# A change to a kernel

A Trainium2 kernel in raw Bass. Each change is traced through the code before it is run; then its result is given, and at the end why.

## The inputs

From the reference program:

~~~python
D_MODEL = 1024
BATCH = 1
SEQ = 4096
DEPTH = 1
HEAD_DIM = 64
ROT_DIM = HEAD_DIM // 4
ROPE_THETA = 500000.0
BLOCK = 128
N_MEM = 256
D_MIX = D_MODEL
C_HEADS = 4
C_W = C_HEADS * HEAD_DIM
A_Q_HEADS = (D_MIX - C_W) // (2 * HEAD_DIM)
A_KV_HEADS = 2
A_GROUP = A_Q_HEADS // A_KV_HEADS
A_W = A_Q_HEADS * HEAD_DIM
A_KV_W = A_KV_HEADS * HEAD_DIM
A_WINDOW = 128
B_HEADS = A_Q_HEADS
B_W = B_HEADS * HEAD_DIM
B_CONFIGS = ((128, 1), (512, 4), (2048, 16))
RMS_EPS = 1e-6
IN_WIDTHS = (A_W, A_KV_W, A_KV_W, A_W,
             B_W, B_W, B_W, B_W,
             C_W, C_W)
D_IN = sum(IN_WIDTHS)
IN_SPLITS = tuple(int(s) for s in np.cumsum(IN_WIDTHS)[:-1])
kernel_name = "hybrid_swa_sink_dilated_memxattn_layer"
_drawn_inputs = setup_inputs
def setup_inputs(seed: int = 0) -> dict:
    key = jax.random.key(seed)
    ks = jax.random.split(key, 10)
    f32 = jnp.float32
    x = jax.random.normal(ks[0], (BATCH, SEQ, D_MODEL), f32)
    mem = jax.random.normal(ks[1], (BATCH, N_MEM, D_MODEL), f32)
    pre_norm = 1.0 + 0.02 * jax.random.normal(ks[2], (DEPTH, D_MODEL), f32)
    w_in = jax.random.normal(ks[3], (DEPTH, D_MODEL, D_IN), f32) * D_MODEL ** -0.5
    sink_a = 0.5 * jax.random.normal(ks[4], (DEPTH, A_Q_HEADS), f32)
    mem_norm = 1.0 + 0.02 * jax.random.normal(ks[5], (DEPTH, D_MODEL), f32)
    w_mem_kv = jax.random.normal(ks[6], (DEPTH, D_MODEL, 2 * C_W), f32) * D_MODEL ** -0.5
    w_out = jax.random.normal(ks[7], (DEPTH, D_MIX, D_MODEL), f32) * D_MIX ** -0.5
    post_norm = 1.0 + 0.02 * jax.random.normal(ks[8], (DEPTH, D_MODEL), f32)
    return {"x": x, "mem": mem, "pre_norm": pre_norm, "w_in": w_in,
            "sink_a": sink_a, "mem_norm": mem_norm, "w_mem_kv": w_mem_kv,
            "w_out": w_out, "post_norm": post_norm}
def setup_inputs(seed=0):
    import zlib
    import numpy as np
    out = dict(_drawn_inputs(seed))
    spreads = {}
    factors = {'sink_a': 8.0, 'mem_norm': 5.989, 'post_norm': 4.222}
    for name, (base, spread) in spreads.items():
        noise = np.random.default_rng([zlib.crc32(name.encode()), seed]).standard_normal(out[name].shape)
        drawn = base * np.exp(spread * noise) if base else spread * noise
        out[name] = __import__('jax').numpy.asarray(drawn.astype(out[name].dtype))
    for name, factor in factors.items():
        out[name] = (out[name] * factor).astype(out[name].dtype)
    return out
~~~

## The kernel

This version passes the check below. Parts that the changes do not touch are left out, as marked.

~~~python
import itertools
from collections import namedtuple
from contextlib import ExitStack
import concourse.bass as bass
from concourse import mybir
F32 = mybir.dt.float32
F32R = mybir.dt.float32r
ALU = mybir.AluOpType
ACT = mybir.ActivationFunctionType
P = 128
D = 1024
KD = D // P
SEQ = 4096
NMEM = 256
HD = 64
CHUNK = 512
HALF = SEQ // 2
NCH = HALF // CHUNK
# ... lines 19 to 22 left out
PAIRS = (("G", 0), ("V", 0), ("R", 0), ("G", 1), ("P", 0), ("V", 1), ("P", 1), ("P", 2), ("L", 0), ("G", 2), ("C", 0), ("G", 3))
V_TILES = (4, 14, 15, 16)
GATE_TILES = (5, 6, 7, 17, 18, 19, 22, 23)
MEM_TILES = (20, 21)
QK_ROWS = 1536
# ... lines 28 to 34 stand in the diff
    with ExitStack() as ctx:
        sb = lambda n, s, d=F32: ctx.enter_context(nc.sbuf_tensor("p_" + n, s, d))
        sem = lambda n: ctx.enter_context(nc.semaphore("p_" + n))
# ... lines 38 to 40 left out
        KH = KD // 2
        NJ = 7
        NP = len(PAIRS)
# ... lines 44 to 72 left out
        ps_t = ctx.enter_context(nc.psum_tensor("p_ps_t", [P, 2, CHUNK], F32))
# ... lines 74 to 79 left out
        mem = m_all[:, 0:2 * D].rearrange("p (t d) -> p t d", d=D)
# ... lines 81 to 105 left out
        def number(g, j):
            return NJ * g + (FIRST.index(j) if g == 0 else j)
# ... lines 108 to 131 left out
        V_NO = numbers(lambda g, n, block: n if kind_of(g) == "V" else None)
# ... lines 133 to 188 left out
        def slots(body, first=0):
# ... lines 190 to 203 left out
        with nc.Block() as block:
# ... lines 205 to 705 left out
            def _(pe):
# ... lines 707 to 711 left out
                def turn(n, src, dst, done):
                    for k in range(KD):
                        last = nc.tensor.transpose(dst[:, k // 4, (k % 4) * P:(k % 4 + 1) * P], src[:, k * P:(k + 1) * P], ident[:])
# ... lines 715 to 720 left out
                def product(g, j):
# ... lines 722 to 737 left out
                    for k in range(KH):
# ... lines 739 to 741 left out
                        last = nc.tensor.matmul(bank, lo, u_hi[j][:, k, :], start=False, stop=k == KH - 1, skip_group_check=True)
                    last.then_inc(multiplied, 1)
                def turn_v(g, block):
# ... lines 745 to 751 left out
                    if n >= 2:
                        of = next(key for key, value in V_NO.items() if value == n - 2)
# ... lines 754 to 758 left out
                    for t in range(CHUNK // P):
                        last = nc.tensor.transpose(ps_t[:, n % 2, t * P:(t + 1) * P], src[:, t * P:(t + 1) * P], ident[:])
# ... lines 761 to 802 left out
            def _(pool):
                for g in range(-1, 3 * NP):
# ... lines 805 to 833 left out
                    nc.gpsimd.tensor_tensor(s4, a12, s2, ALU.subtract).then_inc(w_added, 1)
# ... lines 835 to 837 left out
                for made_, n, of in ((1, 0, spare[:]), (2, 2, w_out[:, 0:KH, CHUNK:]), (3, 1, spare[:]), (4, 3, w_out[:, KH:, 0:CHUNK])):
                    pool.wait_ge(ahead.w_made, made_)
                    pool.dma_start(sc["w_sums"][n * P:(n + 1) * P, :].rearrange("p (k n) -> p k n", n=CHUNK), of).then_inc(
# ... lines 841 to 851 left out
                for part, place in (("qk_hi", early.q[0:HD, 0, :]), ("qk_lo", early.q[HD:P, 0, :])):
                    pool.dma_start(place.bitcast(F32), sc[part][rows["q"], 0:HALF]).then_inc(early.q_loaded, 16)
                for n, (part, k) in enumerate((("qk_hi", early.k_hi), ("qk_lo", early.k_lo))):
# ... lines 855 to 858 left out
                    for s in range(2):
                        for at in (0, HD):
                            place = by_residue(k[at:at + HD, :])[:, :, s * P:(s + 1) * P]
                            src = sc[part][rows["k"], s * HALF:(s + 1) * HALF].rearrange("p (r a) -> p r a", a=P)
                            pool.dma_start(place.bitcast(F32), src).then_inc(early.k_loaded[s], 16)
                pool.wait_ge(multiplied, NJ * (G - 1) + 2)
                pool.dma_start(early.consts.ident, io["ident"]).then_inc(early.consts_loaded, 16)
                pool.dma_start(early.consts.sel, io["sel"]).then_inc(early.consts_loaded, 16)
                pool.dma_start(early.consts.sink[:, 0, :], io["sink"].broadcast_to([P, 6])).then_inc(early.consts_loaded, 16)
# ... lines 868 to 881 left out
def named(**things):
    return namedtuple("Named", list(things))(**things)
class Unit:
    def __init__(self, kind, q, k, keys, tiles, out, column):
        self.kind = kind
        self.q, self.k, self.keys = q, k, keys
        self.tiles, self.out, self.column = tiles, out, column
def units_of(kind, s):
    def far(r):
        return Unit("r16", r, r, 256 if s else 128, [("v16", 0, r), ("v16", 1, r)][0 if s else 0:2 if s else 1], r % 4, r)
# ... lines 892 to 898 stand in the diff
        n = 16 * s + b
        tiles = [("v1", m // 16, m % 16) for m in (n - 1, n) if m >= 0]
        return Unit("r1", b, n, P * len(tiles), tiles, b % 4, (32 if kind == "B" else 0) + b)
    groups = []
    if kind == "B":
        for g in range(2):
            groups.append([far(r + 8 * half) for r in range(4 * g, 4 * g + 4) for half in range(2)])
# ... lines 906 to 913 left out
    place, at = {"r16": lambda: (0, u.q), "r4": lambda: (1, 4 * u.q[1] + u.q[0]),
                 "r1": lambda: (2 if s is None else 1 + s, u.q), "mem": lambda: (s, u.q)}[u.kind]()
# ... lines 916 to 927 left out
    if u.kind in ("r16", "mem"):
# ... lines 929 to 933 left out
def head_group(nc, io, sc, kind, buf, ctx, prev):
# ... lines 935 to 938 left out
    q_row = {"A": QA, "B": QB, "C": QC}[kind]
    y_row = {"A": 0, "B": 384, "C": 768}[kind]
    PLANS = [units_of(kind, s) for s in range(2)]
    FLAT = [[u for g in plan for u in g] for plan in PLANS]
    NU = len(FLAT[0])
    NP = NU // 2
    NG = len(PLANS[0])
# ... lines 946 to 952 stand in the diff
    bank_of = []
    at = 0
# ... lines 955 to 963 left out
    sem = lambda n: ctx.enter_context(nc.semaphore(kind + "_" + n))
    q, k_hi, k_lo, v, pT, ident = buf.q, buf.k_hi, buf.k_lo, buf.v, buf.pT, buf.ident
# ... lines 966 to 985 stand in the diff
    gate_loaded = [sem(f"y_free_gate_loaded{b}") for b in range(2)]
    y_stored = [sem("y_stored0"), buf.last_stored if kind == "C" else sem("y_stored1")]
    mask_loaded = sem("mask_loaded") if prev else None
    scores_ready, max_ready, sums_ready = sem("scores_ready"), sem("max_ready"), sem("sums_ready")
    weighted, turned, turned_copied = sem("weighted"), sem("turned"), sem("turned_copied")
# ... lines 991 to 1002 stand in the diff
    def number(phase):
        return phase[0] * 2 + phase[1]
# ... lines 1005 to 1007 left out
    def loads(sp):
        def load_q(h, s):
# ... lines 1010 to 1014 left out
            if kind == "C":
# ... lines 1016 to 1023 left out
                place, done = n % 3, q_loaded[s]
            else:
# ... lines 1026 to 1035 left out
                place, done = 0, q_loaded
            sp.dma_start(q[0:HD, place, :].bitcast(F32), sc["qk_hi"][rows, cols]).then_inc(done, 16)
            sp.dma_start(q[HD:P, place, :].bitcast(F32), sc["qk_lo"][rows, cols]).then_inc(done, 16)
        def load_k(h, s, parts=("hi", "lo")):
            hi_place, lo_place, row, done = k_hi, k_lo, KB + h * HD, k_loaded[0][s]
# ... lines 1041 to 1051 left out
            for of in parts:
                part, place = (sc["qk_" + of], hi_place if of == "hi" else lo_place)
                for half in range(2):
                    dst, src = place[half * HD:(half + 1) * HD, :], part[bass.ds(row, HD), cols]
                    sp.dma_start(by_residue(dst)[:, :, s * P:(s + 1) * P].bitcast(F32),
                                 src.rearrange("p (r a) -> p r a", a=P)).then_inc(done, 16)
        def load_v(h, s, orders=kinds_v):
            last = NP if s else EARLY
            if kind == "B":
                last = {"v16": 8, "v4": 20 if s else EARLY, "v1": NP if s else EARLY}[orders[-1]]
# ... lines 1062 to 1066 left out
            for n in orders:
                rows = sc[n][s * HALF:(s + 1) * HALF, bass.ds(col, HD)]
                done = far_v_loaded[s] if n == "v16" else v_loaded[s]
# ... lines 1070 to 1097 left out
        for p, first in ((0, 1), (1, 10)) if n == 0 else ((n + 1, 2),):
# ... lines 1099 to 1112 left out
    def tensor_parts(pe):
        def scores(phase, slot):
            h, s = phase
            n = number(phase) * NP + slot
            if slot == 0:
# ... lines 1118 to 1122 left out
                elif isinstance(p, int) and p == 0:
                    pe.wait_ge(buf.early.q_loaded, 32)
                else:
                    pe.wait_ge(q_loaded, 32 * p)
                if kind == "A":
                    pe.wait_ge(k_loaded[h // 3][s], 64)
                elif kind == "C":
                    pe.wait_ge(k_loaded[0][0], 64)
                elif isinstance(h, int) and h == 0:
                    pe.wait_ge(buf.early.k_loaded[s], 64)
                else:
                    pe.wait_ge(k_loaded[0][s], 64 * h)
# ... lines 1135 to 1142 left out
            if prev and isinstance(h, int) and h + s == 0 and slot < NS:
                if slot < prev.NS:
                    pe.wait_ge(prev.max_ready, prev.TOTAL - prev.NS + 1 + slot)
                if slot == 3 and prev.kind == "B":
                    pe.wait_ge(prev.coef_ready, prev.phases)
            ge(pe, max_ready, n - NS + 1)
            keys_hi, keys_lo = later_keys if kind == "A" and h >= 3 else (k_hi, k_lo)
            if kind == "C":
                keys_hi, keys_lo = (k[:, h * NMEM:(h + 1) * NMEM] for k in (k_hi, k_lo))
            for j in range(2):
                u = FLAT[s][2 * slot + j]
                out = ps_s[:, slot % NS, j, 2 * P - u.keys:]
                w = queries_of(q, u, {"B": None, "A": s, "C": number(phase) % 3}[kind])
# ... lines 1156 to 1178 stand in the diff
            if e == 0:
                if kind == "C":
                    pe.wait_ge(v_loaded[0], 16 * heads)
# ... lines 1182 to 1189 left out
            first = 2 * e in first_of
# ... lines 1191 to 1198 left out
            for at in range(2):
                for j in range(2):
# ... lines 1201 to 1205 left out
                    tile += 2 * h if kind == "C" else 0
                    last = nc.tensor.matmul(place_of(ps_o[j * HD:(j + 1) * HD, bank % 2, :], u),
# ... lines 1208 to 1210 left out
            last.then_inc(values_done, 1)
        def turn(phase, e):
# ... lines 1213 to 1218 left out
            for j in range(2):
                u = FLAT[s][2 * e + j]
                for at in range(2 - len(u.tiles), 2):
# ... lines 1222 to 1228 stand in the diff
            dve.wait_ge(coef_ready, 1)
        C1 = 1 if kind == "A" else 0
        def scores(phase, slot):
            h, s = phase
            p = number(phase)
# ... lines 1234 to 1241 left out
            for j in range(2):
                u = FLAT[s][2 * slot + j]
                a = 2 * P - u.keys
                start = sink[:, 1, h:h + 1] if kind == "A" else 3e38
# ... lines 1246 to 1252 stand in the diff
            if (slot, place) == (1, 0):
# ... lines 1254 to 1332 stand in the diff
                last = nc.vector.tensor_scalar(place, place, coef[:, s, u.column:u.column + 1], None, ALU.mult)
            last.then_inc(weighted, 1)
        def copy_queries(phase, slot):
            p = number(phase)
# ... lines 1337 to 1344 left out
        def finish(phase, d):
            if last_of.get(d, -1) >= MERGED:
                finish_bank(phase, d, last_of[d] - MERGED)
        def finish_rest(phase, d):
# ... lines 1349 to 1351 left out
        def add_far(c, g):
            bank = ps_o[:, (MERGED + c) % 2, :].rearrange("p (u r a) -> p u r a", u=4, a=32)
            far = y16.rearrange("p (u r) a -> p u r a", u=2)
            whole = summed.rearrange("p u (r a) -> p u r a", a=32)
            rows = slice(g * HD, (g + 1) * HD)
            for of in range(2):
                last = nc.vector.tensor_tensor(
# ... lines 1359 to 1361 left out
        def finish_bank(phase, d, c):
# ... lines 1363 to 1378 left out
            else:
                nc.vector.tensor_tensor(by, bank, by, ALU.mult).then_inc(bank_read, 1)
        def gated(phase, d):
            if kind != "B" or last_of.get(d, -1) < MERGED:
                return
            h, s = phase
            c = last_of[d] - MERGED
# ... lines 1386 to 1392 stand in the diff
            p = number(phase)
            act.wait_ge(max_ready, p * NP + slot + 1)
            for j in range(2):
# ... lines 1396 to 1412 stand in the diff
            p = number(phase)
            act.wait_ge(turned, p * NP + e + 1)
            if prev and isinstance(p, int) and p == 0 and e < 4:
# ... lines 1416 to 1433 left out
        def copy_queries(phase, slot):
# ... lines 1435 to 1443 left out
                act.wait_ge(q_loaded, 32 * p)
            by = by_residue(q[:, 0, :])
            to = q[:, 1, i * CHUNK:(i + 1) * CHUNK].rearrange("p (b i a) -> p b i a", i=4, a=8)
# ... lines 1447 to 1458 stand in the diff
        sp.dma_start(ahead.yT[:, b, k:k + 4, :], sc["y"][k * P:(k + 4) * P, bass.ts(i, n)].rearrange(
            "(k p) n -> p k n", p=P)).then_inc(ahead.y_loaded[b], 16)
def attend_stage(nc, io, sc, early, probs, ahead):
    with ExitStack() as ctx:
        sb = lambda n, shape, d=F32: ctx.enter_context(nc.sbuf_tensor("a_" + n, shape, d))
        NU = B_UNITS
        sb("early_places", [P, 3 * HALF + 2 * SEQ + FIXED])
        buf = named(
            early=early, last_stored=ahead.last_stored,
            q=early.q,
            k_hi=early.k_hi, k_lo=early.k_lo,
            v={n: sb(n, [P, 2, 16, HD]) for n in ("v16", "v4", "v1")},
# ... lines 1471 to 1481 stand in the diff
        CONSTS = 16 * (3 + len(MASKS))
        groups = []
        for kind in "BAC":
            groups.append(head_group(nc, io, sc, kind, buf, ctx, groups[-1] if groups else None))
        def slots_of(a, c, b, d):
            if not c:
                return [named(new=[v], pair=None, before=None, two_before=None, three_before=None,
# ... lines 1489 to 1505 left out
        def tensor_round(a, c, b, d):
            for i, slot in enumerate(slots_of(a, c, b, d)):
                for v in slot.new:
                    a.parts.scores(a.phase, v)
                if slot.pair:
# ... lines 1511 to 1517 stand in the diff
        def vector_round(a, c, b, d):
            for i, slot in enumerate(slots_of(a, c, b, d)):
                if c:
                    c.parts.exchange(c.phase, i, 0)
# ... lines 1522 to 1530 left out
                if slot.three_before:
                    x, e = slot.three_before
                    x.parts.finish(x.phase, e)
                if slot.four_before:
                    x, e = slot.four_before
                    x.parts.finish_rest(x.phase, e)
                if slot.five_before:
                    x, e = slot.five_before
# ... lines 1539 to 1544 stand in the diff
                    c.parts.exchange(c.phase, i)
                if slot.pair:
                    x, e = slot.pair
                    x.parts.copy(x.phase, e)
                if slot.three_before:
                    x, e = slot.three_before
                    x.parts.keep(x.phase, e)
                for v in slot.new:
# ... lines 1553 to 1558 stand in the diff
                parts = parts_of(g)
                for h, s in itertools.product(range(g.heads), range(2)):
                    a = named(g=g, parts=parts, phase=(h, s))
                    round_(a, c, b, d)
                    c, b, d = a, c, b
            round_(None, c, b, d)
        with nc.Block() as block:
            @block.sync
            def _(sp):
                for b in range(4):
                    sp.wait_ge(early.a_stored[b], early.stored[b])
                B, A, C = (g.loads(sp) for g in groups)
# ... lines 1571 to 1637 left out
                sp.dma_start(ahead.gain, io["post_gain"].broadcast_to([P, D])).then_inc(ahead.gain_loaded, 16)
# ... lines 1639 to 1649 left out
            def _(dve):
# ... lines 1651 to 1654 left out
                nc.vector.tensor_tensor(ahead.w0_lo, ahead.b11, ahead.w0_hi.bitcast(F32),
                                        ALU.subtract).then_inc(ahead.w_lo_ready, 1)
# ... lines 1657 to 1664 left out
            def _(pool):
                B, A, C = groups
                half = KD // 2
                def load_sum(n):
                    pool.wait_ge(A.scores_ready, 6 * A.NP)
                    pool.dma_start(ahead.w_sums[n], sc["w_sums"][n * P:(n + 1) * P, :].rearrange(
                        "p (k n) -> p k n", n=CHUNK)).then_inc(ahead.w_sums_moved, 16)
                def load_w(n):
                    pool.wait_ge(B.done_sem, B.phases * NC)
# ... lines 1674 to 1679 stand in the diff
                for n in range(3):
                    pool.wait_ge(C.done_sem, (1 + n) * NC)
# ... lines 1682 to 1685 left out
                pool.wait_ge(C.y_stored[0], 32 * C.heads)
def finish_stage(nc, io, sc, out, ahead):
    with ExitStack() as ctx:
        sb = lambda n, s, d=F32: ctx.enter_context(nc.sbuf_tensor("f_" + n, s, d))
        sem = lambda n: ctx.enter_context(nc.semaphore("f_" + n))
        TW, KH = 256, KD // 2
# ... lines 1692 to 1723 left out
        def w_low(dve, j):
# ... lines 1725 to 1728 left out
            nc.vector.tensor_tensor(w_lo[:, AT_LO[j] * KH:AT_LO[j] * KH + n, :], w_parts[j][:, 0:n, :],
                              w_hi[:, AT_HI[j]:AT_HI[j] + n, :].bitcast(F32), ALU.subtract).then_inc(w_lo_ready, 1)
# ... lines 1731 to 1760 left out
        with nc.Block() as block:
# ... lines 1762 to 1783 left out
            def _(act):
# ... lines 1785 to 1789 left out
                def part(i, b, j):
                    first = isinstance(i, int) and i == 0
# ... lines 1792 to 1845 left out
            def _(dve):
                def low(i, b, j):
# ... lines 1848 to 1887 left out
                def pair(i, b, more):
# ... lines 1889 to 1897 left out
                    nc.vector.tensor_tensor(o[:, b, 0, CHUNK:], v[:, b, :], ps[:, b, 2, :], ALU.add).then_inc(upper_ready, 1)
                    norm(i, b, 0)
                    dve.wait_ge(multiplied, NM * i + 7)
                    nc.vector.tensor_tensor(o[:, b, 1, 0:CHUNK], v[:, b, :], ps[:, b, 3, :], ALU.add).then_inc(lower_ready, 1)
# ... lines 1902 to 1923 left out
            def _(pe):
                def pair(i, b):
                    for n, j in enumerate(order(i)):
# ... lines 1927 to 1934 left out
                        for k in range(KH):
                            nc.tensor.matmul(bank, y_hi[:, j, k, :], w_hi_at(j, k), start=j < 4 and k == 0, stop=False, skip_group_check=True)
                            nc.tensor.matmul(bank, y_hi[:, j, k, :], w_lo_at(j, k), start=False, stop=False, skip_group_check=True)
                            last = nc.tensor.matmul(bank, y_lo[:, j, k, :], w_hi_at(j, k), start=False, stop=k == KH - 1,
                                                    skip_group_check=True)
                        last.then_inc(multiplied, 1)
# ... lines 1941 to 1945 left out
def build(nc, io, out):
    scratch = lambda n, s, d=F32: nc.dram_tensor("scratch_" + n, s, d, kind="Internal").ap()
    sc = {
        "qk_hi": scratch("qk_hi", [QK_ROWS, SEQ]), "qk_lo": scratch("qk_lo", [QK_ROWS, SEQ]), "w_s": scratch("w_s", [len(PAIRS), 4, P, CHUNK]),
# ... lines 1950 to 1955 stand in the diff
        with ExitStack() as places:
            places.enter_context(nc.sbuf_tensor("probs0", [P, 2 * SEQ], F32))
# ... lines 1958 to 1961 left out
            k_hi, k_lo = (places.enter_context(nc.sbuf_tensor(n, [P, SEQ], F32R)) for n in ("k_hi", "k_lo"))
            fixed = places.enter_context(nc.sbuf_tensor("fixed", [P, FIXED], F32))
            places.enter_context(nc.sbuf_tensor("far_and_middle_values", [P, SEQ], F32))
            w0_hi = places.enter_context(nc.sbuf_tensor("w0_hi", [P, KD // 2, CHUNK], F32R))
        with ExitStack() as places:
            places.enter_context(nc.sbuf_tensor("probs_and_q", [P, 3 * SEQ * 2 + 3 * HALF], F32))
            w_sums = [places.enter_context(nc.sbuf_tensor(f"w_sum{n}", [P, KD // 2, CHUNK], F32)) for n in range(1, 5)]
        at = list(itertools.accumulate([P] + [2 * P] * len(MASKS) + [SEL]))
        consts = named(ident=fixed[:, 0:P], masks={kind: fixed[:, at[i]:at[i + 1]] for i, kind in enumerate(MASKS)},
                       sel=fixed[:, at[3]:at[4]], sink=fixed[:, at[4]:at[4] + 12].rearrange("p (a n) -> p a n", a=2))
        early = named(later_keys=later_keys, consts=consts, consts_loaded=sem("consts_loaded"), q=q, k_hi=k_hi, k_lo=k_lo, q_loaded=sem("q_loaded"), q_copied=sem("q_copied"), k_loaded=[sem(f"k_loaded{s}") for s in range(2)],
                      a_stored=[sem(f"a_stored{b}") for b in range(4)], stored=[])
        sem = lambda n: ctx.enter_context(nc.semaphore("f_" + n))
        differences = named(w_loaded=sem("w_loaded"), w_made=sem("w_made"), w_sums_moved=sem("w_sums_moved"))
        project_stage(nc, io, sc, early, differences)
        probs = ctx.enter_context(nc.sbuf_tensor("probs", [P, 2, B_UNITS, 2 * P], F32))
# ... lines 1978 to 2001 left out
    half, row, a = np.arange(2)[:, None, None], np.arange(16)[None, :, None], np.arange(P)[None, None, :]
# ... lines 2003 to 2005 left out
def constants():
    import numpy as np
    rot = HD // 4
    inv = (np.float32(500000.0) ** (-np.arange(0, rot, 2, dtype=np.float32) / np.float32(rot))).astype(np.float32)
# ... lines 2010 to 2015 left out
    p = np.arange(P)
# ... lines 2017 to 2019 left out
    def mask(q, k, inclusive):
        q, k = q[:, None], k[None, :]
# ... lines 2022 to 2029 stand in the diff
            "sel": sel, "ident": np.eye(P, dtype=np.float32)}
def channels(kind, n):
    def group(part, heads):
        first = [h * HD if h < 8 else 1024 + (h - 8) * HD for h in heads]
        return [f + 16 * part + r for f in first for r in range(16)]
# ... lines 2035 to 2040 left out
    if kind == "P":
        parts = ((1, 0), (2, 0), (3, 0), (1, 1), (2, 1), (3, 1))[2 * n:2 * n + 2]
        return [group(part, range(8 * i, 8 * i + 8)) for part, i in parts]
    return [tile({"C": MEM_TILES, "V": V_TILES, "G": GATE_TILES}[kind][2 * n + t]) for t in range(2)]
# ... lines 2045 to 2065 left out
~~~

## The check

Each version is built for the chip and then run in the instruction-level simulator with its race detector on. The run must end, and the outputs must be finite and agree with the reference within bounds. A version can fail by a data race, a semaphore race, a deadlock, NaN or inf, wrong values, a read of memory that it has not written, or a refusal by the build. The simulator fills memory that was never written with NaN and refuses most reads of bytes that still belong to an earlier tile.

## Change 1, to the kernel above

~~~diff
--- before.py
+++ after.py
@@ -28,7 +28,7 @@
 QA, KA, QB, KB, QC = 0, 384, 512, 896, 1280
 B_UNITS = 48
 MASKS = ("B16", "B4", "B1")
-SEL = 28 + NCH * P
+SEL = 24
 FIXED = 12 * P
 SWAP = [*range(8, 16), *range(8), *range(24, 32), *range(16, 24)]
 def project_stage(nc, io, sc, early, ahead):
@@ -892,7 +892,7 @@
     def middle(c, r):
         n = NCH * s + c
         tiles = [("v4", m // NCH, (m % NCH) * 4 + r) for m in (n - 1, n) if m >= 0]
-        return Unit("r4", (c, r), (n, r), P * len(tiles), tiles, r, 16 + 4 * c + r)
+        return Unit("r4", (c, r), (n, r), P * len(tiles), tiles, r, 16 + 4 * r + c)
     def near(b):
         if kind == "C":
             return Unit("mem", b, 0, 2 * P, [("v1", 0, 0), ("v1", 0, 1)], b % 4, b)
@@ -946,7 +946,7 @@
     EARLY = 13 if kind == "B" else 1
     COPIES = {"B": 4, "A": 4, "C": 0}[kind]
     NS = 3 if kind == "B" else 4
-    TAIL = 18 if kind == "B" else 4
+    TAIL = 14 if kind == "B" else 4
     kinds_v = {"A": ["v1"], "B": ["v16", "v4", "v1"], "C": ["v1"]}[kind]
     last_of = {}
     first_of = {}
@@ -966,20 +966,19 @@
     if kind == "C":
         k_hi, k_lo = (buf.v["v4"][:, i, :, :].rearrange("p t n -> p (t n)").bitcast(F32R) for i in range(2))
         v = {"v1": v["v16"]}
-    probs, stat, coef, work = (buf.probs[:, :, B_UNITS - NU:, :], buf.stat[:, :, :, 0:NU], buf.coef[:, :, 0:NU],
+    probs, stat, coef, work = (buf.probs[:, :, B_UNITS - NU:, :], buf.stat, buf.coef[:, :, 0:NU],
                                buf.work[:, :, 0:NU])
     sink, sel, moved = buf.sink, buf.sel, buf.moved
     masks = {"A": {"r1": buf.masks["B16"]}, "C": {"mem": buf.masks["B4"]},
              "B": {"r16": buf.masks["B16"], "r4": buf.masks["B4"], "r1": buf.masks["B1"]}}[kind]
-    gate, picked = buf.gate, buf.picked
+    gate, middles = buf.gate, buf.middles
     y16, summed = buf.probs[:, 0, 0:8, 0:P], buf.probs[:, 0, 8:12, 0:P]
-    sel16, col16, col4 = sel[:, 0:8], sel[:, 8:24], sel[:, 24:28]
-    group4 = sel[:, 28:].rearrange("p (b n) -> p b n", n=P)
+    sel16, col16 = sel[:, 0:8], sel[:, 8:24]
     ps_s, ps_t, ps_o, ps_x = buf.ps_s, buf.ps_t, buf.ps_o, buf.ps_s[:, 3, :, :].rearrange("p a n -> p (a n)")
     q_loaded = [sem(f"q_loaded{s}") for s in range(2)] if kind == "C" else sem("q_loaded")
     q_copied = buf.early.q_copied if kind == "B" else sem("q_copied") if kind == "A" else None
     natural_copied = sem("natural_copied") if kind == "B" else None
-    k_loaded = [[sem(f"k_loaded{i}{s}") for s in range(2)] for i in range(2)]
+    k_loaded = [[sem(f"k_loaded{i}{s}") for s in range({"A": 2, "B": 2 - 2 * i, "C": 1 - i}[kind])] for i in range(2)]
     later_keys = buf.early.later_keys
     v_loaded = [sem(f"v_loaded{s}") for s in range(2)]
     far_v_loaded = [sem(f"far_v_loaded{s}") for s in range(2)] if kind == "B" else None
@@ -991,12 +990,21 @@
     values_done = sem("values_done")
     bank_read = sem("bank_read")
     coef_ready = sem("coef_ready")
-    step, exps_ready = sem("step"), sem("exps_ready")
+    step, exps_ready = (sem("step"), sem("exps_ready")) if kind != "C" else (None, None)
     if kind == "B":
         kept, y_ready, shifted = sem("kept"), sem("y_ready"), sem("shifted")
         spread, gathered, spread_back, gathered_back = sem("spread"), sem("gathered"), sem("spread_back"), sem("gathered_back")
+        weights_ready, middle_stored, middle_loaded, middle_back = (sem(n) for n in (
+            "weights_ready", "middle_stored", "middle_loaded", "middle_back"))
     done_sem = y_ready if kind == "B" else bank_read
-    DVE_STEPS = 8 if kind == "B" else 1
+    DVE_STEPS = 5
+    def stat_of(s, x, u):
+        n = {"r16": lambda: 16 * x + u.q, "r4": lambda: 32 + 8 * u.q[1] + 4 * x + u.q[0],
+             "r1": lambda: (64 if kind == "B" else 0) + 16 * x + u.q, "mem": lambda: 16 * x + u.q}[u.kind]()
+        return stat[:, s, n:n + 1]
+    def near_stat(s, x):
+        first = (64 if kind == "B" else 0) + 16 * x
+        return stat[:, s, first:first + 16]
     def stored_half(of, h, s, g):
         at = s * HALF + g * HALF // 2
         return of[bass.ds(y_row + h * HD, HD), at:at + HALF // 2]
@@ -1156,23 +1164,16 @@
                 nc.tensor.matmul(out, w, keys_of(keys_hi, u), start=True, stop=False)
                 last = nc.tensor.matmul(out, w, keys_of(keys_lo, u), start=False, stop=True)
             last.then_inc(scores_ready, 1)
-        def exchange(phase, slot):
-            p, s = number(phase), phase[1]
-            if kind == "B" and slot == 4:
-                pe.wait_ge(spread, p + 1)
+        def gather(phase, slot):
+            if kind == "B" and slot == 11:
+                pe.wait_ge(spread, number(phase) + 1)
                 for x in range(2):
-                    nc.tensor.matmul(ps_x[:, 16 * x:16 * x + 16], moved[:, x, :], col16, start=True, stop=True)
-                for b in range(NCH):
-                    last = nc.tensor.matmul(ps_x[:, 128 + 32 * b:160 + 32 * b].rearrange("p (x n) -> p x n", x=2), group4[:, b, :],
-                                            stat[:, s, :, 16:32], start=True, stop=True)
+                    last = nc.tensor.matmul(ps_x[:, 16 * x:16 * x + 16], moved[:, x, :], col16, start=True, stop=True)
                 last.then_inc(gathered, 1)
-            if kind == "B" and slot == 13:
-                pe.wait_ge(spread_back, p + 1)
-                nc.tensor.matmul(ps_x[:, 64:80], moved[:, 2, :], col16, start=True, stop=True)
-                for r in range(NCH):
-                    last = nc.tensor.matmul(ps_x[:, 256 + 16 * r:272 + 16 * r], group4[:, r, :], work[:, 7, 16:32],
-                                            start=True, stop=True)
-                last.then_inc(gathered_back, 1)
+        def give_back(phase, slot):
+            if kind == "B" and slot == 7:
+                pe.wait_ge(spread_back, number(phase) + 1)
+                nc.tensor.matmul(ps_x[:, 64:80], moved[:, 2, :], col16, start=True, stop=True).then_inc(gathered_back, 1)
         def times_values(phase, e):
             h, s = phase
             p = number(phase)
@@ -1222,7 +1223,7 @@
                     last = nc.tensor.transpose(ps_t[:, e % 2, j, at * P:(at + 1) * P],
                                                probs[:, s, 2 * e + j, at * P:(at + 1) * P], ident[:])
             last.then_inc(turned, 1)
-        return named(scores=scores, exchange=exchange, turn=turn, times_values=times_values)
+        return named(scores=scores, gather=gather, give_back=give_back, turn=turn, times_values=times_values)
     def vector_parts(dve):
         if kind == "A":
             nc.vector.tensor_scalar(sink[:, 1, :], sink[:, 0, :], -1.0, None, ALU.mult).then_inc(coef_ready, 1)
@@ -1246,7 +1247,7 @@
                 last = nc.vector.tensor_tensor_reduce(
                     out=probs[:, s, 2 * slot + j, a:], in0=ps_s[:, slot % NS, j, a:], in1=masks[u.kind][:, a:],
                     scale=-SCALE, scalar=start, op0=ALU.add, op1=ALU.min,
-                    accum_out=stat[:, s, 0, u.column:u.column + 1])
+                    accum_out=stat_of(s, 0, u))
             last.then_inc(max_ready, 1)
         def inverse(phase, slot, place):
             p, s = number(phase), phase[1]
@@ -1254,79 +1255,71 @@
                 dve.wait_ge(sums_ready, p * NP + NP)
                 if kind == "A":
                     dve.wait_ge(exps_ready, p + 1)
-                    nc.vector.tensor_tensor(work[:, 1, :], work[:, 0, :], stat[:, s, 1, :], ALU.add).then_inc(step, 1)
+                    nc.vector.tensor_tensor(work[:, 1, :], work[:, 0, :], near_stat(s, 1), ALU.add).then_inc(step, 1)
                     dve.wait_ge(step, p + 1)
-                nc.vector.reciprocal(coef[:, s, :], work[:, 1, :] if kind == "A" else stat[:, s, 1, :]).then_inc(coef_ready, 1)
+                nc.vector.reciprocal(coef[:, s, :], work[:, 1, :] if kind == "A" else near_stat(s, 1)).then_inc(coef_ready, 1)
         def exchange(phase, slot, place):
             p, s = number(phase), phase[1]
             at = (slot, place)
             done = p * DVE_STEPS
-            m1 = stat[:, s, 0, 32:48]
-            x = ps_x[:, 0:64].rearrange("p (a x n) -> p a x n", a=2, x=2)
+            far = ps_x[:, 0:32].rearrange("p (x b) -> p x b", x=2)
+            middle = middles.rearrange("p (b x c) -> p x c b", x=2, c=NCH)
+            by_chunk = lambda of: of.rearrange("p (c b) -> p c b", b=NCH)
             low, ex, inv = work[:, 1, 0:16], work[:, 3, :], work[:, 6, 0:16]
             if at == (1, 2):
+                dve.wait_ge(gathered, p + 1)
+                nc.vector.tensor_tensor(work[:, 0, 0:16], far[:, 0, :], near_stat(s, 0), ALU.min).then_inc(step, 1)
+            if at == (2, 0):
+                dve.wait_ge(step, done + 1)
+                dve.wait_ge(middle_loaded, 64 * p + 64)
+                nc.vector.tensor_tensor(by_chunk(low), middle[:, 0, :, :], by_chunk(work[:, 0, 0:16]), ALU.min).then_inc(step, 1)
+            if at == (2, 1):
+                dve.wait_ge(step, done + 2)
+                nc.vector.tensor_tensor(work[:, 2, 0:16], low, far[:, 0, :], ALU.subtract)
+                nc.vector.tensor_tensor(by_chunk(work[:, 2, 16:32]), by_chunk(low), middle[:, 0, :, :], ALU.subtract)
+                nc.vector.tensor_tensor(work[:, 2, 32:48], low, near_stat(s, 0), ALU.subtract).then_inc(shifted, 1)
+            if at == (4, 0):
+                dve.wait_ge(exps_ready, p + 1)
                 dve.wait_ge(sums_ready, p * NP + NP)
-                nc.vector.tensor_tensor(moved[:, 0:2, :].rearrange("p x (r a) -> p x r a", a=8),
-                                        stat[:, s, :, 0:16].unsqueeze(3).broadcast_to([P, 2, 16, 8]),
-                                        sel16.unsqueeze(1).unsqueeze(1).broadcast_to([P, 2, 16, 8]), ALU.mult).then_inc(spread, 1)
-            if at == (5, 2):
-                dve.wait_ge(gathered, p + 1)
-                nc.vector.tensor_tensor(picked[:, 0:128].rearrange("p (n r) -> p n r", r=NCH),
-                                        ps_x[:, 128:256].rearrange("p (n r) -> p n r", r=NCH),
-                                        col4.unsqueeze(1).broadcast_to([P, 32, NCH]), ALU.mult).then_inc(step, 1)
-                nc.vector.tensor_tensor(work[:, 0, 0:16], x[:, 0, 0, :], m1, ALU.min).then_inc(step, 1)
-            if at == (6, 0):
-                dve.wait_ge(step, done + 1)
-                nc.vector.reduce_sum(ps_x[:, 32:64].rearrange("p (n b) -> p b n", b=NCH),
-                                     picked[:, 0:128].rearrange("p (b n r) -> p b n r", b=NCH, r=NCH),
-                                     mybir.AxisListType.X).then_inc(step, 1)
-            if at == (6, 1):
+                nc.vector.tensor_tensor(work[:, 4, 0:16], ex[:, 0:16], far[:, 1, :], ALU.mult)
+                nc.vector.tensor_tensor(by_chunk(work[:, 4, 16:32]), by_chunk(ex[:, 16:32]), middle[:, 1, :, :], ALU.mult)
+                nc.vector.tensor_tensor(work[:, 4, 32:48], ex[:, 32:48], near_stat(s, 1), ALU.mult).then_inc(step, 1)
+            if at == (4, 1):
                 dve.wait_ge(step, done + 3)
-                nc.vector.tensor_tensor(low, x[:, 1, 0, :], work[:, 0, 0:16], ALU.min).then_inc(step, 1)
-            if at == (6, 2):
-                dve.wait_ge(step, done + 4)
-                nc.vector.tensor_tensor(work[:, 2, 0:32].rearrange("p (a n) -> p a n", a=2),
-                                        low.unsqueeze(1).broadcast_to([P, 2, 16]), x[:, :, 0, :], ALU.subtract)
-                nc.vector.tensor_tensor(work[:, 2, 32:48], low, m1, ALU.subtract).then_inc(shifted, 1)
-            if at == (9, 0):
-                dve.wait_ge(exps_ready, p + 1)
-                nc.vector.tensor_tensor(work[:, 4, 0:32].rearrange("p (a n) -> p a n", a=2),
-                                        ex[:, 0:32].rearrange("p (a n) -> p a n", a=2), x[:, :, 1, :], ALU.mult)
-                nc.vector.tensor_tensor(work[:, 4, 32:48], ex[:, 32:48], stat[:, s, 1, 32:48], ALU.mult).then_inc(step, 1)
-            if at == (9, 1):
-                dve.wait_ge(step, done + 5)
                 nc.vector.reduce_sum(work[:, 5, 0:16], work[:, 4, :].rearrange("p (a n) -> p n a", a=3),
                                      mybir.AxisListType.X).then_inc(step, 1)
-            if at == (9, 2):
-                dve.wait_ge(step, done + 6)
+            if at == (4, 2):
+                dve.wait_ge(step, done + 4)
                 nc.vector.reciprocal(inv, work[:, 5, 0:16]).then_inc(step, 1)
-            if at == (10, 0):
-                dve.wait_ge(step, done + 7)
+            if at == (5, 0):
+                dve.wait_ge(step, done + 5)
+                nc.vector.tensor_tensor(work[:, 7, 0:16], ex[:, 0:16], inv, ALU.mult)
+                nc.vector.tensor_tensor(work[:, 7, 16:32].rearrange("p (b c) -> p c b", c=NCH), by_chunk(ex[:, 16:32]),
+                                        by_chunk(inv), ALU.mult).then_inc(weights_ready, 1)
                 nc.vector.tensor_tensor(coef[:, s, 32:48], ex[:, 32:48], inv, ALU.mult)
-                nc.vector.tensor_tensor(work[:, 7, 0:32].rearrange("p (a n) -> p a n", a=2),
-                                        ex[:, 0:32].rearrange("p (a n) -> p a n", a=2),
-                                        inv.unsqueeze(1).broadcast_to([P, 2, 16]), ALU.mult).then_inc(shifted, 1)
-            if at == (10, 1):
-                dve.wait_ge(shifted, 2 * p + 2)
+            if at == (5, 1):
+                dve.wait_ge(weights_ready, p + 1)
                 nc.vector.tensor_tensor(moved[:, 2, :].rearrange("p (n a) -> p n a", a=8),
                                         work[:, 7, 0:16].unsqueeze(2).broadcast_to([P, 16, 8]),
                                         sel16.unsqueeze(1).broadcast_to([P, 16, 8]), ALU.mult).then_inc(spread_back, 1)
-            if at == (14, 0):
+            if at == (9, 0):
                 dve.wait_ge(gathered_back, p + 1)
-                nc.vector.tensor_tensor(picked[:, 0:64].rearrange("p (n b) -> p n b", b=NCH),
-                                        ps_x[:, 256:320].rearrange("p (n b) -> p n b", b=NCH),
-                                        col4.unsqueeze(1).broadcast_to([P, 16, NCH]), ALU.mult).then_inc(step, 1)
-                nc.vector.tensor_copy(coef[:, s, 0:16], ps_x[:, 64:80])
-            if at == (14, 1):
-                dve.wait_ge(step, done + 8)
-                nc.vector.reduce_sum(coef[:, s, 16:32].rearrange("p (c r) -> p r c", r=NCH),
-                                     picked[:, 0:64].rearrange("p (r c b) -> p r c b", r=NCH, b=NCH),
-                                     mybir.AxisListType.X).then_inc(coef_ready, 1)
+                nc.vector.tensor_copy(coef[:, s, 0:16], ps_x[:, 64:80]).then_inc(coef_ready, 1)
+        def spread_far(phase, slot):
+            if kind != "B" or slot != 9:
+                return
+            p, s = number(phase), phase[1]
+            dve.wait_ge(sums_ready, p * NP + 8)
+            nc.vector.tensor_tensor(moved[:, 0:2, :].rearrange("p x (r a) -> p x r a", a=8),
+                                    stat[:, s, 0:32].rearrange("p (x r) -> p x r", x=2).unsqueeze(3).broadcast_to([P, 2, 16, 8]),
+                                    sel16.unsqueeze(1).unsqueeze(1).broadcast_to([P, 2, 16, 8]), ALU.mult).then_inc(spread, 1)
         def scale(phase, e):
             h, s = phase
             p = number(phase)
             if e == 0:
                 dve.wait_ge(coef_ready, p + 1 + C1)
+            if kind == "B" and e == 8:
+                dve.wait_ge(middle_back, 64 * p + 64)
             for j in range(2):
                 u = FLAT[s][2 * e + j]
                 place = probs[:, s, 2 * e + j, 2 * P - u.keys:]
@@ -1386,7 +1379,7 @@
             dve.wait_ge(bank_read, number(phase) * NC + c + 1)
             by = gate[:, s, :].rearrange("p (u r a) -> p u r a", u=4, a=HD)[:, :, :, 32 * c:32 * c + 32]
             nc.vector.tensor_tensor(by, summed.rearrange("p u (r a) -> p u r a", a=32), by, ALU.mult).then_inc(y_ready, 1)
-        return named(scores=scores, exchange=exchange if kind == "B" else inverse, scale=scale, finish=finish, finish_rest=finish_rest, gated=gated, copy_queries=copy_queries)
+        return named(scores=scores, exchange=exchange if kind == "B" else inverse, spread_far=spread_far, scale=scale, finish=finish, finish_rest=finish_rest, gated=gated, copy_queries=copy_queries)
     def scalar_parts(act):
         def scores(phase, slot):
             h, s = phase
@@ -1396,17 +1389,17 @@
                 u = FLAT[s][2 * slot + j]
                 place = probs[:, s, 2 * slot + j, 2 * P - u.keys:]
                 last = nc.scalar.activation(place, place, ACT.Exp, scale=-1.0,
-                                            bias=stat[:, s, 0, u.column:u.column + 1],
-                                            accum_out=stat[:, s, 1, u.column:u.column + 1])
+                                            bias=stat_of(s, 0, u),
+                                            accum_out=stat_of(s, 1, u))
             last.then_inc(sums_ready, 1)
         def exchange(phase, slot):
             p, s = number(phase), phase[1]
             if kind == "A" and slot == 0:
                 act.wait_ge(max_ready, p * NP + NP)
-                nc.scalar.activation(work[:, 0, :], stat[:, s, 0, :], ACT.Exp,
+                nc.scalar.activation(work[:, 0, :], near_stat(s, 0), ACT.Exp,
                                      bias=sink[:, 0, phase[0]:phase[0] + 1]).then_inc(exps_ready, 1)
-            if kind == "B" and slot == 7:
-                act.wait_ge(shifted, 2 * p + 1)
+            if kind == "B" and slot == 3:
+                act.wait_ge(shifted, p + 1)
                 nc.scalar.activation(work[:, 3, :], work[:, 2, :], ACT.Exp).then_inc(exps_ready, 1)
         def copy(phase, e):
             h, s = phase
@@ -1447,12 +1440,30 @@
             of = by[:, 4 * i:4 * i + 4, :].rearrange("p i (b a) -> p b i a", a=8)
             nc.scalar.activation(to, of.bitcast(F32), ACT.Copy).then_inc(q_copied, 1)
         return named(scores=scores, exchange=exchange, copy=copy, keep=keep, copy_queries=copy_queries)
+    def pool_parts(pool):
+        def gather(phase):
+            p, s = number(phase), phase[1]
+            pool.wait_ge(sums_ready, p * NP + 20)
+            pool.dma_start(sc["middle_stats"], stat[:, s, 32:64]).then_inc(middle_stored, 16)
+            pool.wait_ge(middle_stored, 32 * p + 16)
+            for b in range(NCH):
+                pool.dma_start(middles[:, 8 * b:8 * b + 8],
+                               sc["middle_stats"][32 * b:32 * b + 32, :].rearrange("j (r e) -> r j e", r=NCH)).then_inc(middle_loaded, 16)
+        def give_back(phase):
+            p, s = number(phase), phase[1]
+            pool.wait_ge(weights_ready, p + 1)
+            pool.dma_start(sc["middle_weights"], work[:, 7, 16:32]).then_inc(middle_stored, 16)
+            pool.wait_ge(middle_stored, 32 * p + 32)
+            for r in range(NCH):
+                pool.dma_start(coef[:, s, 16 + 4 * r:20 + 4 * r],
+                               sc["middle_weights"][32 * r:32 * r + 32, :].rearrange("j (b c) -> b j c", c=NCH)).then_inc(middle_back, 16)
+        return named(gather=gather, give_back=give_back)
     return named(
         kind=kind, heads=heads, phases=2 * heads, NP=NP, NS=NS, TAIL=TAIL, EARLY=EARLY, TOTAL=TOTAL,
         scores_ready=scores_ready, values_done=values_done, max_ready=max_ready, turned=turned,
         turned_copied=turned_copied, bank_read=bank_read, coef_ready=coef_ready, done_sem=done_sem, y_stored=y_stored,
         q_copied=q_copied, copied_by=copied_by, natural_copied=natural_copied,
-        loads=loads, tensor_parts=tensor_parts, vector_parts=vector_parts, scalar_parts=scalar_parts)
+        loads=loads, tensor_parts=tensor_parts, vector_parts=vector_parts, scalar_parts=scalar_parts, pool_parts=pool_parts)
 def load_y(sp, sc, ahead, i, b, rows=(0, KD // 2)):
     n = ahead.yT.shape[3]
     for k in rows:
@@ -1471,11 +1482,11 @@
             gate=sb("gate", [P, 2, HALF // 2]),
             probs=probs,
             pT=sb("pT", [P, 4, 2, 2 * P]),
-            stat=sb("stat", [P, 2, 2, NU]),
+            stat=sb("stat", [P, 2, 2 * NU]),
             coef=sb("coef", [P, 2, NU]),
             masks=early.consts.masks, ident=early.consts.ident, sink=early.consts.sink, sel=early.consts.sel,
             work=sb("work", [P, 8, NU]),
-            moved=sb("moved", [P, 3, P]), picked=sb("picked", [P, P]),
+            moved=sb("moved", [P, 3, P]), middles=sb("middles", [P, 32]),
             ps_s=ctx.enter_context(nc.psum_tensor("a_ps_s", [P, 4, 2, 2 * P], F32)),
             ps_t=ctx.enter_context(nc.psum_tensor("a_ps_t", [P, 2, 2, 2 * P], F32)),
             ps_o=ctx.enter_context(nc.psum_tensor("a_ps_o", [P, 2, CHUNK], F32)))
@@ -1511,7 +1522,9 @@
                     x, e = slot.pair
                     x.parts.turn(x.phase, e)
                 if c:
-                    c.parts.exchange(c.phase, i)
+                    c.parts.give_back(c.phase, i)
+                for v in slot.new:
+                    a.parts.gather(a.phase, v)
                 if slot.two_before and slot.two_before[1] % 2:
                     for x, e in (slot.three_before, slot.two_before):
                         x.parts.times_values(x.phase, e)
@@ -1539,6 +1552,8 @@
                     x.parts.gated(x.phase, e)
                 if c:
                     c.parts.exchange(c.phase, i, 2)
+                for v in slot.new:
+                    a.parts.spread_far(a.phase, v)
         def scalar_round(a, c, b, d):
             for i, slot in enumerate(slots_of(a, c, b, d)):
                 if c:
@@ -1553,6 +1568,11 @@
                     a.parts.scores(a.phase, v)
                 if a:
                     a.parts.copy_queries(a.phase, i)
+        def pool_round(a, c, b, d):
+            if c and c.g.kind == "B":
+                c.parts.give_back(c.phase)
+            if a and a.g.kind == "B":
+                a.parts.gather(a.phase)
         def rounds(eng, round_, parts_of):
             c = b = d = None
             for g in groups:
@@ -1674,6 +1694,7 @@
                     rows, at = ((0, 0), (half, 0), (half, CHUNK))[n]
                     pool.dma_start((ahead.b11, ahead.b21, ahead.b22)[n], io["w_out"][rows * P:(rows + half) * P, at:at + CHUNK].rearrange(
                         "(k p) n -> p k n", p=P)).then_inc(ahead.w_loaded, 16)
+                rounds(pool, pool_round, lambda g: g.pool_parts(pool))
                 for n in range(4):
                     pool.wait_ge(A.done_sem, (9 + n) * NC)
                     load_sum(n)
@@ -1950,6 +1971,7 @@
         **{n: scratch(n, [SEQ, len(V_TILES) * P]) for n in ("v16", "v4", "v1")}, "gate": scratch("gate", [D, SEQ]), "y": scratch("y", [D, SEQ]),
         "mk_hi": scratch("mk_hi", [256, NMEM]), "mk_lo": scratch("mk_lo", [256, NMEM]),
         "mv": scratch("mv", [NMEM, 256]), "w_sums": scratch("w_sums", [4 * P, KD // 2 * CHUNK]),
+        "middle_stats": scratch("middle_stats", [P, 32]), "middle_weights": scratch("middle_weights", [P, 16]),
     }
     with ExitStack() as ctx:
         sem = lambda n: ctx.enter_context(nc.semaphore("e_" + n))
@@ -2022,8 +2044,7 @@
         return np.concatenate([np.where(k >= q if inclusive else k > q, 0.0, NEG), np.where(k <= q, 0.0, NEG)], 1).astype(np.float32)
     j = p[:, None]
     n = lambda m: np.arange(m)[None, :]
-    sel = np.concatenate([j % 8 == n(8), j // 8 == n(16), j // 32 == n(4)]
-                         + [j == 32 * b + n(P) % 32 for b in range(NCH)], 1).astype(np.float32)
+    sel = np.concatenate([j % 8 == n(8), j // 8 == n(16)], 1).astype(np.float32)
     order = token_order()
     return {"cos": cos[:, order], "sin": sin[:, order], "maskB16": mask(at16, at16, True), "maskB4": mask(at4q, at4k, True),
             "maskB1": mask(at1, at1, True), "maskA": mask(at1, at1, False), "maskC": np.zeros((P, 2 * P), np.float32),
~~~

### Trace

1. Hunks in order.
 - `SEL` falls to 24, and the host `sel` loses its 4 and 512 columns.
 - Middle column becomes `16 + 4 * r + c`.
 - B's `TAIL` goes 18 to 14.
 - `stat` becomes `[P, 2, 96]` with `stat_of`/`near_stat`; `picked` becomes `middles [P, 32]`.
 - `k_loaded`, `step` and `exps_ready` are trimmed; `weights_ready`, `middle_stored`, `middle_loaded`, `middle_back` are added; `DVE_STEPS` is 5.
 - PE `exchange` splits into `gather` (slot 11) and `give_back` (slot 7).
 - DVE `exchange` is rewritten, `spread_far` added, `scale` waits at `e == 8`.
 - ACT `exchange` moves to slot 3.
 - New `pool_parts` and `pool_round`, with two DRAM scratches.

2. Constants. `at` becomes 128, 384, 640, 896, 920; `sel` is columns 896:920 and sink is 920:932, inside 1536. `sel16` and `col16` take 8 + 16 = 24 columns, which the host concatenation supplies. `stat` keeps its size and `middles` is smaller than `picked`, so space closes.

3. Layout of `stat` for B. r16 gives `16x + q`, 0..31. r4 gives `32 + 8r + 4x + c`, 32..63. r1 gives `64 + 16x + b`, 64..95. The ranges are disjoint and every column has a unit. A and C use 0..31, and `near_stat` is 16 wide there, matching `work` and `coef` cut to NU = 16.

4. Do the DRAM round trips place the same values? Store: row j holds `8r + 4x + c`. Load b: rows 32b..32b+31 as `r j e`, so partition 32r+j receives row 32b+j, residue r, in columns 8b + 4x + c. The removed matmul gave partition n row 32b + n%32 with residue n//32: the same. `"p (b x c) -> p x c b"` then pairs with `(c b)`, index 4c+b, as before. Back: `work[:, 7, 16:32]` is written at 4b+c; load r puts row 32r+j, column 4b+c, into partition 32b+j, `coef` column 16+4r+c. The unit's new column agrees. The removed form gave `work[32r + n%32, 4c + n//32]`: equal.

5. Are those DMAs legal? Destination `[128, 8]` against source `(4, 32, 8)`: 1024 elements each, same order; the give-back is 512 each. The SBUF side keeps partitions in dim 0, and the innermost runs are contiguous. Whether the builder insists on equal dimension lists is not settled by the printed lines, and the Trainium skill does not say. This stays a residual risk.

6. Does `sums_ready >= p*NP + 20` cover all middle units? The group lines are left out. Far units are 16, slots 0..7. The passing code's `load_v` lists 20 for `v4` with s = 1, and `EARLY` is 13. An order of middles 8..11, near 12..15, middles 16..19, near 20..23 meets both. So 20 agrees with existing constants, and `e == 8` is the first middle pair. ACT waits `max_ready` before each exp, so the minima are ordered before the store too.

7. Pool order. Round 0: `gather(0)`. Round 1: `give_back(0)`, `gather(1)`. `middle_stored`: store to 16, wait 16; weights to 32, wait 32; next stats to 48, wait 48. Phase p waits 32p+16 and 32p+32, each with one DMA outstanding, so no other increment can fill it. B's final give-back comes when a is A's first phase. The wait also follows the DMA page's point that completion needs the full increment before a dependent DMA is issued.

8. Can `middles` or `middle_stats` be overwritten early? `gather(p+1)` follows `give_back(p)`, which waits `weights_ready` p+1. That increment is at (5, 0) behind `step` done+5, after (4, 0) read `middles` and (2, 0) waited `middle_loaded` 64p+64. Closed. For `middle_weights` and `work[:, 7]`: their next writes follow (5, 0) of p+1, in round p+2; DVE has passed `middle_back` 64p+64 in `scale(p, 8)` by then if that pair precedes it. A tail of 14 out of 24 leaves pairs 0..9 for round p+1, so pair 8 lies there; the slot lines are left out, but 14 enlarges that share over 18.

9. Steps per phase: (1, 2) one, (2, 0) two, (4, 0) three, (4, 1) four, (4, 2) five. Waits done+1..done+5 match, and 5p is right for the last phase. `shifted` is now one per phase; ACT waits p+1. `ex` is read after `exps_ready`; `inv` after done+5; `work[:, 7, 0:16]` after `weights_ready`. In p = 0 and p = 11 alike the numbers fit.

10. PSUM `ps_x`, bank 3 of `ps_s`. DVE reads `far` at (1, 2), (2, 1), (4, 0); `give_back` is released by `spread_back` at (5, 1), later. The copy at (9, 0) waits `gathered_back`. `gather` of the next phase waits `spread`, raised at the end of slot 9 after that copy. Does `start=True` at columns 64:80 destroy `far`? The PSUM page says it clears bits, not data, and `far` is finished anyway. Each DVE op has at most one PSUM input.

11. Is `moved` safe? `moved[:, 0:2]` is rewritten after (1, 2) waited `gathered`; `moved[:, 2]` after (9, 0) waited `gathered_back`. `spread_far` waits `sums_ready` p*NP+8, all far units. Closed.

12. Deadlock: PE slot 7 waits DVE (5, 1); DVE (2, 0) waits Pool, which waits ACT of the previous round; ACT slot 3 waits DVE (2, 1). PE slot 11 waits DVE slot 9, which waits ACT slot 7. All point backwards. A's score slot 3 waits B's `coef_ready` total, which needs PE slot 7; formerly it needed slot 13. Placement lines are left out, but the requirement moved 6 slots earlier and the tail only 4. `scale(0)` waits for (9, 0) instead of (14, 1), an advance of 5 against 4.

13. `coef[:, s, 16:32]`, written by DMA: readers of phase p−2 are DVE scales before (5, 0) of p, which releases the DMA. B's `e == 8` wait covers all four loads. Bank 3 passes to A after `coef_ready`, now carried by the last reader itself.

14. Trimmed semaphores: B has `[0][s]`, A both, C only `[0][0]`, and the printed C wait uses that one. In `load_k`, `k_loaded[0][s]` would fail for C with s = 1; its call is left out. `step` and `exps_ready` for C are reached only under A or B.

15. Forecast: no printed line leads to a failure. The riskiest new access is the reload of `middles`, closed by `weights_ready` before the next gather and `middle_loaded` 64p+64 before the read. The unequal DMA dimension lists and the unseen slot table remain as doubt. A pass is expected.

Verdict before the run: it passes the check (chance of passing: 77 in 100).

### Result

The version failed with a data race.

~~~text
RaceCondition: Single-core race (core 0)
READ(a_stat) without proper synchronization with prior op WRITE(a_stat) which is DVE instruction #875, but this READ is only synchronized with DVE instructions through #874.
Prior Instruction I-19266 : DVE TENSOR_TENSOR_REDUCE_ADD_MIN out=[dt.float32@probs_set+11776:[[24576, 128], [1, 256]], dt.float32@a_stat_set+71:[[192, 128], [1, 1]]] in=[dt.float32@a_ps_s_set+1024:[[2048, 128], [1, 256]], dt.float32@fixed_set+640:[[1536, 128], [1, 256]], 300000000000000000000000000000000000000, -0.125] isa_opcode=174 verify=True op_name=TENSOR_TENSOR_REDUCE_ADD_MIN rd1_en=True subdim=0 shape=CustomDveShape.TTSS imm2=0.0 row=1 perf_max=0 stateful=False 
Current Instruction I-19277 : DVE TensorTensor wait:S[B_gathered]>=1 out=[dt.float32@a_work_set:[[384, 128], [1, 16]]] in=[dt.float32@a_ps_s_set+1536:[[2048, 128], [1, 16]], dt.float32@a_stat_set+64:[[192, 128], [1, 16]]] op=AluOpType.min  update:S[B_step]++1
~~~

## Why change 1 failed

Another version passed the same check. Against the failing version:

~~~diff
--- before.py
+++ after.py
@@ -1267,6 +1267,7 @@
             by_chunk = lambda of: of.rearrange("p (c b) -> p c b", b=NCH)
             low, ex, inv = work[:, 1, 0:16], work[:, 3, :], work[:, 6, 0:16]
             if at == (1, 2):
+                dve.wait_ge(max_ready, p * NP + NP)
                 dve.wait_ge(gathered, p + 1)
                 nc.vector.tensor_tensor(work[:, 0, 0:16], far[:, 0, :], near_stat(s, 0), ALU.min).then_inc(step, 1)
             if at == (2, 0):
~~~

At `(1, 2)` DVE computes `far[:, 0, :]` min `near_stat(s, 0)`. For B the second operand is `stat` columns 64..79, written by the near units' `accum_out=stat_of(s, 0, u)`. The message's writer puts `a_stat+71` (64 + 7) and probs at 11776 = 46 × 256: unit 46, the first of slot 23, the last slot. The reader waits only `B_gathered >= 1`. PE raises that at slot 11, after `spread_far`, which needs `sums_ready` p*NP + 8. So `gathered` says nothing about slot 23. Coverage through #874 likely comes from PE's `ge(pe, max_ready, n - NS + 1)` by way of the next phase's scores.

Before the change, m1 was first read at `(5, 2)`, after `(1, 2)` had waited `sums_ready` p*NP + NP, which ACT raises behind `max_ready`. The change moved that wait to `(4, 0)`.

The repair's `max_ready` p*NP + NP is raised by the last slot's second reduction: a cure.

The rule comes from the message and the Trainium skill's VectorE page: program order does not make a same-engine read-after-write safe. That page measured one intervening DVE op as enough, and unit 47's reduction intervenes, so harm on a chip is not settled (not run).

The trace in hindsight. No step asked who orders `near_stat(s, 0)` at `(1, 2)`. Step 9 counted "(1, 2) one" and checked the counts of `step`, `shifted`, `exps_ready` and `weights_ready`, but not this operand; step 10 looked at the same instruction for `far` alone. Step 3 proved that columns 64..95 have writers, but not that the writes had completed.

The diff shows it: `dve.wait_ge(sums_ready, p * NP + NP)`, printed as an unmarked context line, stood under `(1, 2)` and now falls under the added `(4, 0)`. The new wait, `gathered`, goes back to `spread_far` and p*NP + 8, while the near columns need p*NP + 24. Step 11 quoted that 8 and closed `moved` with it, without asking what else stood behind `gathered`.

Step 15's "no printed line leads to a failure" was therefore false. Step 8's "pairs 0..9" was inferred from a tail of 14 and is not shown by any printed line. The doubt of steps 5 and 15 about DMA dimension lists is settled for the build and simulator: the passing version keeps those DMAs.

To carry over. When an exchange is split so that part of it starts earlier, follow each operand of the first consumer back to its last writer, same-engine VectorE writers included, and check that the remaining semaphore counts that write, above all where a full-count wait has moved to a later step.
